# A change to a kernel

A Trainium2 kernel in raw Bass. Each change is traced through the code before it is run; then its result is given, and at the end why.

## The inputs

From the reference program:

~~~python
D_MODEL = 1024
BATCH = 1
SEQ = 1024
DEPTH = 2
DEC_BATCH = 8
DEC_SEQ = 8
PAST_LEN = 2048
PAGE_SIZE = 128
N_A_LAYERS = DEPTH // 2
N_B_LAYERS = DEPTH - N_A_LAYERS
A_HEADS = 8
A_DQK = D_MODEL // 16
A_DV = D_MODEL // A_HEADS
A_CHUNK = 64
A_F_BIAS_LO = 3.0
A_F_BIAS_HI = 6.0
B_HEADS = 8
B_D_NOPE = 128
B_D_ROPE = 64
B_D_V = 128
B_KV_RANK = D_MODEL // 4
B_Q_RANK = D_MODEL // 2
Q_BLOCK = 128
ROPE_THETA = 10000.0
ATTN_SCALE = (B_D_NOPE + B_D_ROPE) ** -0.5
N_EXPERTS = 16
N_GROUPS = 4
EXPERTS_PER_GROUP = N_EXPERTS // N_GROUPS
TOP_K = 2
D_EXPERT = D_MODEL // 2
MOE_BLOCK = 128
ALPHA = (2 * DEPTH) ** 0.25
BETA = (8 * DEPTH) ** -0.25
EPS = 1e-6
kernel_name = 'yoco_mlstm_mla_grouped_moe_decoder_step'
f32 = jnp.float32
~~~

The reference program's inputs, by name, type and shape:

~~~text
x_prompt: float32 [1, 1024, 1024]
x_sample: float32 [8, 8, 1024]
cache_latent: float32 [160, 128, 256]
cache_krope: float32 [160, 128, 64]
page_table: int32 [8, 16]
state_C: float32 [1, 8, 8, 64, 128]
state_n: float32 [1, 8, 8, 64]
state_m: float32 [1, 8, 8]
c_prompt: float32 [1, 1024]
c_sample: float32 [8, 1024]
ada_w: float32 [2, 1024, 6144]
ada_b: float32 [2, 6144]
ln_g: float32 [2, 2, 1024]
ln_b: float32 [2, 2, 1024]
a_w_in: float32 [1, 1024, 3088]
a_b_gates: float32 [1, 16]
a_norm_g: float32 [1, 1024]
a_w_out: float32 [1, 1024, 1024]
b_w_kv_a: float32 [1024, 320]
b_kv_norm_g: float32 [256]
b_w_uk: float32 [256, 8, 128]
b_w_uv: float32 [256, 8, 128]
b_w_dq: float32 [1, 1024, 512]
b_q_norm_g: float32 [1, 512]
b_w_uq: float32 [1, 512, 1536]
b_w_o: float32 [1, 1024, 1024]
router_w: float32 [1024, 16]
router_b: float32 [16]
e_w_gate: float32 [2, 16, 1024, 512]
e_w_up: float32 [2, 16, 1024, 512]
e_w_down: float32 [2, 16, 512, 1024]
~~~

## The kernel

This version passes the check below. Parts that the changes do not touch are left out, as marked.

~~~python
from contextlib import ExitStack
import numpy as np
import concourse.bass as bass
from concourse import mybir
F32 = mybir.dt.float32
F32R = mybir.dt.float32r
I32 = mybir.dt.int32
ALU = mybir.AluOpType
ACT = mybir.ActivationFunctionType
AX = mybir.AxisListType.X
P = 128
D = 1024
KD = D // P
HALF = 512
SEQ = 1024
BATCHES, STEPS = 8, 8
NSAMP = BATCHES * STEPS
N = SEQ + NSAMP
PT = SEQ // P
TILES = PT + 1
# ... lines 21 to 23 left out
AUG = DV + 1
PAIRS = H // 2
A_IN = 3072
GATES = 2 * H
# ... lines 28 to 34 left out
FE = 512
FT = FE // P
# ... lines 37 to 39 left out
SCALE = float(NOPE + ROPE) ** -0.5
NEG = -1.0e30
SHIFT1, SCALE1, GATE1, SHIFT2, SCALE2, GATE2 = range(6)
class Shared:
    pass
def rows_of(t):
    return NSAMP if t is TILES - 1 else P
def load_mods(eng, g, dst, layer, which, sample, sem):
    at = (layer * 6 + which) * D
    if not sample:
        eng.dma_start(dst[:, :], g.mods[0:1, at:at + D].broadcast_to([P, D])).then_inc(sem, 16)
    else:
        for b in range(BATCHES):
            src = g.mods[1 + b:2 + b, at:at + D].broadcast_to([STEPS, D])
            eng.dma_start(dst[b * STEPS:(b + 1) * STEPS, :], src).then_inc(sem, 16)
def stage_ada(nc, g):
    CH = 2 * 6 * D // HALF
    RING = 3
    with nc.cleanup_on_exit(), ExitStack() as ctx:
        def sb(n, s, d=F32):
            return ctx.enter_context(nc.sbuf_tensor(n, s, d))
        def sem(n):
            return nc.alloc_semaphore(f"ada_{n}")
        w = sb("ada_w_ring", [P, RING, KD * HALF])
        bias = sb("ada_bias_ring", [9, RING, HALF])
        out = sb("ada_out", [9, RING, HALF])
# ... lines 66 to 68 left out
        ps = ctx.enter_context(nc.psum_tensor("ada_ps", [P, RING, HALF], F32))
        s_c, s_exp, s_silu = sem("c_loaded"), sem("c_exp"), sem("silu_ready")
        s_w = [sem(f"w_loaded{i}") for i in range(RING)]
        s_mm, s_ev = sem("chunk_summed"), sem("chunk_out")
        s_st = [sem(f"mods_stored{i}") for i in range(RING)]
        block = ctx.enter_context(nc.Block())
        @block.sync
        def _(sp):
            sp.dma_start(c[:], g.cT).then_inc(s_c, 16)
            with sp.Fori(0, CH // RING) as i:
                for r in range(RING):
                    j = i * RING + r
                    sp.wait_ge(s_mm, j + 1)
                    sp.dma_start(w[:, r, :], g.ada_w[bass.ds(j, 1)].rearrange("o p n -> (o p) n")).then_inc(s_w[r], 16)
                    sp.wait_ge(s_ev, j + 1)
# ... lines 84 to 91 stand in the diff
            nc.scalar.activation(ex[:], c[:], ACT.Exp, scale=-1.0).then_inc(s_exp, 1)
            with act.Fori(0, CH // RING) as i:
                for r in range(RING):
                    j = i * RING + r
                    act.wait_ge(s_ev, j + 1 + RING)
                    act.dma_start(g.mods[:, bass.ds(j * HALF, HALF)], out[:, r, :]).then_inc(s_st[r], 16)
            for r in range(RING):
                act.wait_ge(s_st[r], 16 * (CH // RING) + 16)
        @block.vector
        def _(v):
# ... lines 102 to 107 left out
            v.sem_inc(s_ev, RING)
            for r in range(RING):
                v.sem_inc(s_st[r], 16)
            with v.Fori(0, CH // RING) as i:
                for r in range(RING):
                    j = i * RING + r
                    v.wait_ge(s_mm, j + 1 + RING)
                    v.wait_ge(s_w[r], 32 * i + 32)
                    v.wait_ge(s_st[r], 16 * i + 16)
                    nc.vector.tensor_tensor(out[:, r, :], ps[0:9, r, :], bias[:, r, :], ALU.add).then_inc(s_ev, 1)
        @block.tensor
        def _(pe):
            pe.sem_inc(s_mm, RING)
            pe.wait_ge(s_silu, 1)
            with pe.Fori(0, CH // RING) as i:
                for r in range(RING):
                    j = i * RING + r
                    pe.wait_ge(s_w[r], 32 * i + 32)
                    pe.wait_ge(s_ev, j + 1)
                    for k in range(KD):
                        mm = nc.tensor.matmul(ps[0:9, r, :], sc[:, k * 9:(k + 1) * 9],
# ... lines 129 to 174 stand in the diff
                nc.vector.scalar_tensor_tensor(out=h[0:n, :], in0=scale[0:n, :], scalar=1.0, in1=x,
                                               op0=ALU.add, op1=ALU.mult)
                v.drain()
                nc.vector.tensor_tensor(h[0:n, :], h[0:n, :], shift[0:n, :], ALU.add)
# ... lines 179 to 242 stand in the diff
            return ctx.enter_context(nc.sbuf_tensor(n, s, d))
        def sem(n):
            return nc.alloc_semaphore(f"g_{n}")
        bg = sb("g_bias", [P, GATES])
        mn = sb("g_min", [P, TILES, H])
        ab = sb("g_abs", [P, TILES, H])
        lf = sb("g_logf", [P, TILES, H])
        btok = sb("g_btok", [P, TILES, H])
        bh = sb("g_bh", [H, N])
        uh = sb("g_uh", [H, N])
        ca = sb("g_ca", [H, N])
        cb = sb("g_cb", [H, N])
        e3 = sb("g_e3", [H, 3, N])
# ... lines 256 to 261 left out
        psb = ctx.enter_context(nc.psum_tensor("g_psb", [P, HALF], F32))
        psh = ctx.enter_context(nc.psum_tensor("g_psh", [P, 6, HALF], F32))
        s_ld, s_ab, s_e, s_ln, s_lf, s_b, s_u, s_t = (sem(x) for x in (
            "loaded", "abs_ready", "exp_ready", "ln_ready", "logf_ready", "b_summed", "u_ready", "turned_in"))
        s_args, s_exps, s_dd, s_back, s_st, s_gates = (sem(x) for x in (
            "exp_args", "exps_ready", "decay_diag", "turned_back", "m_stored", "gates_out"))
        block = ctx.enter_context(nc.Block())
# ... lines 269 to 273 left out
        def _(sp):
            sp.dma_start(bg[:], g.a_b_gates.broadcast_to([P, GATES])).then_inc(s_ld, 16)
            sp.dma_start(mprev[:, PT:NC], g.state_mT).then_inc(s_ld, 16)
            sp.wait_ge(s_args, 1)
            sp.dma_start(g.m_out, mout[:]).then_inc(s_st, 16)
            sp.wait_ge(s_st, 16)
        @block.vector
        def _(v):
# ... lines 282 to 317 left out
            src, dst = ca, cb
            k = 1
            while k < CP:
# ... lines 321 to 328 left out
                src, dst = dst, src
# ... lines 330 to 411 left out
def stage_mlstm(nc, g):
    with nc.cleanup_on_exit(), ExitStack() as ctx:
        def sb(n, s, d=F32):
            return ctx.enter_context(nc.sbuf_tensor(n, s, d))
        def sem(n):
            return nc.alloc_semaphore(f"m_{n}")
        qkvo = sb("m_qkvo", [P, 2, A_IN])
# ... lines 419 to 431 left out
        hh = sb("m_hh", [P, H, AUG])
# ... lines 433 to 440 left out
        ps = ctx.enter_context(nc.psum_tensor("m_ps", [P, 8, HALF], F32))
# ... lines 442 to 445 left out
        s_c, s_T, s_qk, s_Md, s_A, s_E, s_S, s_P, s_kv = (sem(x) for x in (
            "side_loaded", "qk_turned", "qkT_ready", "M_diag", "exponents", "exp_ready", "scores", "weighted", "keys_values_ready"))
        s_N, s_comb, s_U, s_C, s_free, s_var, s_sd, s_gate, s_y, s_yT, s_out, s_set, s_qb, s_st, s_turning = (sem(x) for x in (
            "heads_summed", "heads_combined", "state_added", "state_ready", "slot_read", "variance",
            "deviation", "gate_ready", "y_ready", "y_turned", "y_out", "tables_set", "by_batch", "states_stored", "turning"))
        block = ctx.enter_context(nc.Block())
        @block.sync
        def _(sp):
# ... lines 454 to 456 left out
            with sp.Fori(0, PT // 2) as i:
                for par in range(2):
                    t = i * 2 + par
                    sp.wait_ge(s_free, t + 1)
                    sp.dma_start(qkvo[:, par, :], g.qkvo[bass.ds(t * P, P), :]).then_inc(s_ld[par], 16)
            sp.wait_ge(s_free, PT + 1)
            sp.dma_start(qkvo[0:NSAMP, 0, :], g.qkvo[SEQ:N, :]).then_inc(s_ld[0], 16)
# ... lines 464 to 471 left out
        def _(pe):
            T = nc.tensor
            def front(t, par, i, n, sample):
                pe.wait_ge(s_ld[par], 16 * i + 16)
                if not (isinstance(t, int) and t == 0):
                    pe.wait_ge(s_comb, 2 * t)
                    pe.sem_inc(s_turning, 1)
# ... lines 479 to 482 left out
                mm.then_inc(s_T, 1)
# ... lines 484 to 565 left out
        def _(po):
# ... lines 567 to 571 left out
            def chunk(t, par, i, n):
# ... lines 573 to 641 left out
        def _(v):
# ... lines 643 to 673 left out
            def chunk(t, n, sample, last=False):
# ... lines 675 to 753 left out
def stage_out_proj(nc, g, layer, weight):
    with nc.cleanup_on_exit(), ExitStack() as ctx:
        def sb(n, s, d=F32):
            return ctx.enter_context(nc.sbuf_tensor(f"o{layer}_{n}", s, d))
        def sem(n):
            return nc.alloc_semaphore(f"o{layer}_{n}")
# ... lines 760 to 765 left out
        gate, scale, shift = sb("gate", [P, D]), sb("scale", [P, D]), sb("shift", [P, D])
        h2 = sb("h2", [P, 2, D])
        hT = sb("hT", [P, KD, P])
        ps = ctx.enter_context(nc.psum_tensor(f"o{layer}_ps", [P, 2, D], F32))
        psT = ctx.enter_context(nc.psum_tensor(f"o{layer}_psT", [P, KD, P], F32))
        psR = ctx.enter_context(nc.psum_tensor(f"o{layer}_psR", [P, HALF], F32))
        s_w, s_ld, s_mods, s_mix, s_Y, s_read, s_var, s_sd, s_h2, s_T, s_hT, s_R, s_done, s_z = (sem(x) for x in (
            "w_loaded", "side_loaded", "mods_loaded", "mix_staged", "y_summed", "y_read", "variance", "deviation",
            "h2_ready", "h2_turned", "h2T_ready", "logits_summed", "logits_out", "zero_row"))
        s_st = [sem("h2_stored0"), sem("h2_stored1")]
        block = ctx.enter_context(nc.Block())
        @block.sync
        def _(sp):
# ... lines 779 to 784 left out
            def store(t, par, n):
                sp.wait_ge(s_h2, t + 2)
                sp.dma_start(g.h2[bass.ds(t * P, n), :], h2[0:n, par, :]).then_inc(s_st[par], 16)
# ... lines 788 to 799 left out
        def _(po):
            po.sem_inc(s_mix, 1)
            def stage(t, par, n):
                po.wait_ge(s_Y, t + 1)
                nc.gpsimd.tensor_copy(mix[:, par, :, 0:n], g.mixT[:, :, bass.ds(t * P, n)])
                po.drain()
                po.sem_inc(s_mix, 1)
            with po.Fori(0, PT // 2) as i:
                for par in range(2):
                    stage(i * 2 + par, par, P)
            stage(PT, 0, NSAMP)
        @block.tensor
        def _(pe):
# ... lines 813 to 835 left out
            slot = [0]
# ... lines 837 to 914 left out
def stage_route(nc, g, layer):
    with nc.cleanup_on_exit(), ExitStack() as ctx:
        def sb(n, s, d=F32):
            return ctx.enter_context(nc.sbuf_tensor(f"r{layer}_{n}", s, d))
        def sem(n):
            return nc.alloc_semaphore(f"r{layer}_{n}")
# ... lines 921 to 923 left out
        oh = [sb("first", sh3), sb("second", sh3)]
# ... lines 925 to 940 left out
        ps = ctx.enter_context(nc.psum_tensor(f"r{layer}_ps", [P, 2, HALF], F32))
        s_ld, s_e, s_oh, s_cnt, s_dest, s_sc = (sem(x) for x in (
            "loaded", "exp_ready", "choices", "counted", "dest_ready", "scattered"))
        block = ctx.enter_context(nc.Block())
        @block.sync
        def _(sp):
            sp.dma_start(rb[:], g.router_b.broadcast_to([P, E])).then_inc(s_ld, 16)
            sp.dma_start(ids[:], g.const["token_ids"]).then_inc(s_ld, 16)
            sp.dma_start(g.slot_token, g.const["no_token"].rearrange("s (p o) -> (s p) o", o=1)).then_inc(s_ld, 16)
        @block.scalar
        def _(act):
            nc.scalar.activation(sc[:], g.logits[:], ACT.Exp, scale=-1.0)
            act.drain()
            act.sem_inc(s_e, 1)
        @block.tensor
        def _(pe):
            pe.wait_ge(s_oh, 1)
            b2 = both[:].rearrange("p t e -> p (t e)")
            nc.tensor.matmul(ps[:, 0, 0:TILES * E], g.tri[:, 2, :], b2, start=True, stop=True)
            nc.tensor.matmul(ps[:, 1, 0:TILES * E], g.ones[:], b2, start=True, stop=True)
            pe.drain()
            pe.sem_inc(s_cnt, 1)
        @block.gpsimd
        def _(po):
            po.wait_ge(s_ld, 48)
            po.wait_ge(s_dest, 1)
            n = 0
            for k in range(2):
                for t in range(TILES):
                    r = rows_of(t)
                    nc.gpsimd.indirect_dma_start(
                        g.slot_token, bass.IndirectOffsetOnAxis(g.dest[0:r, k, t:t + 1], axis=0),
                        ids[0:r, t:t + 1], None).then_inc(s_sc, 16)
                    n += 16
            po.wait_ge(s_sc, n)
# ... lines 976 to 1090 left out
def stage_experts(nc, g, layer):
    with nc.cleanup_on_exit(), ExitStack() as ctx:
        def sb(n, s, d=F32):
            return ctx.enter_context(nc.sbuf_tensor(f"e{layer}_{n}", s, d))
        def sem(n):
            return nc.alloc_semaphore(f"e{layer}_{n}")
        UNIT = KD * FE
        PIECES = 4
        PC = UNIT // PIECES
        raw = sb("raw", [P, 3, UNIT])
        wh, wl = sb("wh", [P, 3, UNIT], F32R), sb("wl", [P, 3, UNIT], F32R)
# ... lines 1102 to 1105 left out
        hh, hl = sb("hh", [P, FT, P], F32R), sb("hl", [P, FT, P], F32R)
        y = sb("y", [P, D])
        psX = ctx.enter_context(nc.psum_tensor(f"e{layer}_psX", [P, KD, P], F32))
        psG = ctx.enter_context(nc.psum_tensor(f"e{layer}_psG", [P, 2, FE], F32))
        psH = ctx.enter_context(nc.psum_tensor(f"e{layer}_psH", [P, FT, P], F32))
        psY = ctx.enter_context(nc.psum_tensor(f"e{layer}_psY", [P, 2, HALF], F32))
        s_raw = [sem(f"weights_loaded{z}") for z in range(3)]
        s_hi = [sem(f"upper_parts{z}") for z in range(3)]
        s_lo = [sem(f"lower_parts{z}") for z in range(3)]
# ... lines 1115 to 1117 left out
        s_silu, s_hid, s_ht, s_hh, s_hl, s_out, s_st, s_fill, s_end = (sem(n) for n in (
            "silu_ready", "hidden_ready", "hidden_turned", "hT_upper", "hT_lower", "y_out", "y_stored", "unused_filled", "passed"))
        block = ctx.enter_context(nc.Block())
        def table(eng, t, at):
            most = E - 1 if t is g.slot_expert else SLOTS
            return eng.value_load(t[0:1, bass.ds(at, 1)], min_val=0, max_val=most)
        def slots(eng, body):
            used = table(eng, g.slots_used, 0)
            with eng.Fori(0, SLOTS) as b:
                with eng.If(used > b):
                    body(b)
                eng.drain()
        @block.sync
        def _(sp):
            def load(e):
                for z, src in enumerate((g.e_gate, g.e_up, g.e_down)):
                    sp.dma_start(raw[:, z, :].rearrange("p (k f) -> p k f", k=KD if z < 2 else FT),
                                 src[bass.ds(e, 1)].rearrange("o (k p) f -> p (o k) f", p=P)).then_inc(s_raw[z], 16)
            load(table(sp, g.slot_expert, 0) + layer * E)
            def slot(b):
                with sp.If(table(sp, g.slot_fresh, b + 1) > 0):
                    e = table(sp, g.slot_expert, b + 1) + layer * E
                    for z, src in enumerate((g.e_gate, g.e_up, g.e_down)):
                        sp.wait_ge(s_lo[z], b * PIECES + PIECES)
                        sp.dma_start(raw[:, z, :].rearrange("p (k f) -> p k f", k=KD if z < 2 else FT),
                                     src[bass.ds(e, 1)].rearrange("o (k p) f -> p (o k) f", p=P)
                                     ).then_inc(s_raw[z], 16)
                with sp.Else():
                    for z in range(3):
# ... lines 1147 to 1153 stand in the diff
                    with sp.If(used > b):
                        sp.sem_inc(s_fill, 16)
# ... lines 1156 to 1161 stand in the diff
            def gather(b):
                po.dma_start(tok[:], g.slot_token[bass.ds(b * P, P), :]).then_inc(s_tok, 16)
                po.wait_ge(s_tok, 16 * b + 16)
                po.sem_inc(s_ask, 1)
                nc.gpsimd.indirect_dma_start(xg[:], None, g.h2, bass.IndirectOffsetOnAxis(tok[:], axis=0)
                                             ).then_inc(s_x, 16)
            gather(0)
            def slot(b):
# ... lines 1170 to 1172 left out
            slots(po, slot)
        @block.tensor
        def _(pe):
            T = nc.tensor
            def turn(b):
                pe.wait_ge(s_x, 16 * b + 16)
                pe.sem_inc(s_end, 1)
                for k in range(KD):
                    mm = T.transpose(psX[:, k, :], xg[:, k * P:(k + 1) * P], g.ident[:])
                mm.then_inc(s_xt, 1)
            def product(out, upper, lower, z, piece, n, w, first, last):
                for i in range(n):
                    k = piece * n + i
                    cols = w(k)
                    T.matmul(out, upper[:, k, :], wh[:, z, cols], start=first and i == 0, stop=False)
                    T.matmul(out, upper[:, k, :], wl[:, z, cols], start=False, stop=False)
                    mm = T.matmul(out, lower[:, k, :], wh[:, z, cols], start=False, stop=last and i == n - 1)
                return mm
            def slot(b):
                pe.wait_ge(s_xl, b + 1)
                pe.wait_ge(s_hid, b + 1)
                for z in range(2):
                    for c in range(PIECES):
                        pe.wait_ge(s_lo[z], b * PIECES + c + 1)
# ... lines 1197 to 1205 left out
                pe.wait_ge(s_hl, b + 1)
                pe.wait_ge(s_out, b + 1)
                for c in range(PIECES):
                    pe.wait_ge(s_lo[2], b * PIECES + c + 1)
# ... lines 1210 to 1217 left out
        def _(act):
            S = nc.scalar
            def upper(z, b):
                act.wait_ge(s_raw[z], b * 16 + 16)
                for c in range(PIECES):
                    S.copy(wh[:, z, c * PC:(c + 1) * PC], raw[:, z, c * PC:(c + 1) * PC]).then_inc(s_hi[z], 1)
            def next_upper(z, b, fresh):
# ... lines 1225 to 1227 left out
                with act.Else():
                    act.sem_inc(s_hi[z], PIECES)
# ... lines 1230 to 1236 left out
            def slot(b):
                fresh = table(act, g.slot_fresh, b + 1)
                act.wait_ge(s_used[0], b + 1)
                S.activation(hid[:], psG[:, 0, :], ACT.Silu).then_inc(s_silu, 1)
                next_upper(0, b, fresh)
                act.wait_ge(s_ht, b + 1)
                S.copy(hh[:], psH[:]).then_inc(s_hh, 1)
# ... lines 1244 to 1262 left out
        def _(v):
            V = nc.vector
            def lower(z, b, pieces=range(PIECES)):
                for c in pieces:
                    v.wait_ge(s_hi[z], b * PIECES + c + 1)
                    at = slice(c * PC, (c + 1) * PC)
                    V.tensor_tensor(wl[:, z, at], raw[:, z, at], wh[:, z, at].bitcast(F32), ALU.subtract
                                    ).then_inc(s_lo[z], 1)
            def next_lower(z, b, fresh, pieces=range(PIECES)):
                with v.If(fresh > 0):
                    lower(z, b + 1, pieces)
                with v.Else():
                    v.wait_ge(s_hi[z], b * PIECES + 2 * PIECES)
                    v.sem_inc(s_lo[z], len(pieces))
                v.drain()
            def lower_x(b):
                v.wait_ge(s_xh, b + 1)
                V.tensor_tensor(xl[:], psX[:], xh[:].bitcast(F32), ALU.subtract).then_inc(s_xl, 1)
            def slot(b):
# ... lines 1282 to 1285 left out
                V.tensor_tensor(hid[:], hid[:], psG[:, 1, :], ALU.mult).then_inc(s_hid, 1)
                v.wait_ge(s_hh, b + 1)
                V.tensor_tensor(hl[:], psH[:], hh[:].bitcast(F32), ALU.subtract).then_inc(s_hl, 1)
# ... lines 1289 to 1293 left out
            for z in range(3):
                lower(z, 0)
            lower_x(0)
            slots(v, slot)
def stage_combine(nc, g, layer, last):
    with nc.cleanup_on_exit(), ExitStack() as ctx:
        def sb(n, s, d=F32):
# ... lines 1301 to 1307 stand in the diff
        ya, yb = sb("ya", [P, 2, D]), sb("yb", [P, 2, D])
        s_ld, s_mods, s_first, s_both, s_gated, s_var, s_sd, s_off, s_norm, s_x, s_st = (sem(x) for x in (
            "side_loaded", "mods_loaded", "first_weighted", "both_summed", "gated", "variance", "deviation",
            "offset_ready", "normalised", "x_ready", "y_stored"))
        s_g = [sem("rows_gathered0"), sem("rows_gathered1")]
        block = ctx.enter_context(nc.Block())
        @block.sync
        def _(sp):
            r = 2 * layer + 1
            sp.dma_start(lg[:], g.ln_g[r:r + 1, :].broadcast_to([P, D])).then_inc(s_ld, 16)
            sp.dma_start(lb[:], g.ln_b[r:r + 1, :].broadcast_to([P, D])).then_inc(s_ld, 16)
            load_mods(sp, g, gate[:, 0, :], layer, GATE2, False, s_mods)
            load_mods(sp, g, gate[:, 1, :], layer, GATE2, True, s_mods)
            if last:
                with sp.Fori(0, PT) as t:
# ... lines 1323 to 1329 left out
        def _(po):
            def gather(t):
                n, par = rows_of(t), t % 2
# ... lines 1333 to 1338 left out
            po.wait_ge(s_mods, 16 + 16 * BATCHES)
            for t in range(TILES):
                n = rows_of(t)
                po.wait_ge(s_both, t + 1)
                z = zr[0:n, t % RING, :]
# ... lines 1344 to 1347 left out
        def _(act):
            def first(t):
                n, par = rows_of(t), t % 2
                act.wait_ge(s_g[par], 32 * (t // 2) + 32)
                if t >= RING:
                    act.wait_ge(s_x, t - RING + 1)
                nc.scalar.activation(zr[0:n, t % RING, :], ya[0:n, par, :], ACT.Copy,
                                     scale=g.weight[0:n, 0, t:t + 1]).then_inc(s_first, 1)
            first(0)
# ... lines 1357 to 1370 stand in the diff
            v.wait_ge(s_ld, 32)
            def both(t):
                n, z = rows_of(t), zr[0:rows_of(t), t % RING, :]
                v.wait_ge(s_first, t + 1)
                V.scalar_tensor_tensor(out=z, in0=yb[0:n, t % 2, :], scalar=g.weight[0:n, 1, t:t + 1], in1=z,
                                       op0=ALU.mult, op1=ALU.add).then_inc(s_both, 1)
            def finish(t):
                n, z = rows_of(t), zr[0:rows_of(t), t % RING, :]
# ... lines 1379 to 1383 left out
            for t in range(TILES):
                n, par, z = rows_of(t), t % 2, zr[0:rows_of(t), t % RING, :]
# ... lines 1386 to 1390 left out
                for a in range(2):
                    V.bn_stats(stats[0:n, a, :], z[:, a * HALF:(a + 1) * HALF])
# ... lines 1393 to 1404 left out
def stage_latents(nc, g):
    with nc.cleanup_on_exit(), ExitStack() as ctx:
        def sb(n, s, d=F32):
            return ctx.enter_context(nc.sbuf_tensor(f"l_{n}", s, d))
        def sem(n):
            return nc.alloc_semaphore(f"l_{n}")
# ... lines 1411 to 1413 left out
        scale, shift = sb("scale", [P, 2, D]), sb("shift", [P, 2, D])
# ... lines 1415 to 1417 left out
        xT, hT = sb("xT", [P, KD, P]), sb("hT", [P, KD, P])
# ... lines 1419 to 1422 left out
        psT = ctx.enter_context(nc.psum_tensor("l_psT", [P, 2 * KD, P], F32))
# ... lines 1424 to 1427 left out
        s_ld, s_mods, s_h, s_T, s_xT, s_mm, s_ss, s_ms, s_sd, s_nrm, s_post, s_out = (sem(x) for x in (
            "side_loaded", "mods_loaded", "h_ready", "turned", "xT_ready", "projected", "squares_summed",
            "mean_squares", "roots", "normalised", "latents_turned", "latents_out"))
        s_st = [sem("rows_stored0"), sem("rows_stored1")]
        block = ctx.enter_context(nc.Block())
        @block.sync
        def _(sp):
# ... lines 1435 to 1442 left out
            def store(t, par, n):
                sp.wait_ge(s_nrm, t + 1)
                sp.dma_start(g.lat[bass.ds(t * P, n), :], lat[0:n, par, :]).then_inc(s_st[par], 16)
                sp.dma_start(g.krope[bass.ds(t * P, n), :], kr[0:n, par, 0, :]).then_inc(s_st[par], 16)
# ... lines 1447 to 1453 left out
        def _(pe):
            T = nc.tensor
            pe.sem_inc(s_T, 1)
            pe.wait_ge(s_ld, 80)
            def project(t, n):
                pe.wait_ge(s_h, t + 1)
# ... lines 1460 to 1464 left out
                mm.then_inc(s_T, 1)
# ... lines 1466 to 1472 left out
                mm.then_inc(s_mm, 1)
            def turn_latents(t, par, n):
# ... lines 1475 to 1480 left out
                T.transpose(psL[:, 2, 0:n], kr[0:n, par, :, :].rearrange("p a r -> p (a r)"),
                            g.ident[0:n, 0:n]).then_inc(s_post, 1)
# ... lines 1483 to 1494 left out
        def _(act):
# ... lines 1496 to 1498 left out
            def front(t, n):
                act.wait_ge(s_T, t + 2)
                if not (isinstance(t, int) and t == 0):
                    act.wait_ge(s_mm, t)
# ... lines 1503 to 1507 left out
                act.wait_ge(s_mm, t + 1)
# ... lines 1509 to 1532 left out
        def _(v):
# ... lines 1534 to 1537 left out
            v.wait_ge(s_mods, 32 + 32 * BATCHES)
            def modulate(t, n, z):
                x = g.x[0:n, bass.ds(t, 1), :].rearrange("p o d -> p (o d)")
                v.wait_ge(s_T, t + 1)
                V.tensor_copy(xrow[0:n, :], x)
                V.scalar_tensor_tensor(out=h[0:n, :], in0=scale[0:n, z, :], scalar=1.0, in1=x,
                                       op0=ALU.add, op1=ALU.mult)
                v.drain()
                V.tensor_tensor(h[0:n, :], h[0:n, :], shift[0:n, z, :], ALU.add)
                v.drain()
                v.sem_inc(s_h, 1)
# ... lines 1549 to 1588 left out
def stage_heads(nc, g):
    with nc.cleanup_on_exit(), ExitStack() as ctx:
        def sb(n, s, d=F32):
            return ctx.enter_context(nc.sbuf_tensor(f"a_{n}", s, d))
        def sem(n):
            return nc.alloc_semaphore(f"a_{n}")
# ... lines 1595 to 1605 left out
        s_c, s_w, s_job, s_ja, s_jv, s_S, s_max, s_exp, s_nrm, s_T, s_pT, s_o = (sem(x) for x in (
            "trig_loaded", "weights_loaded", "job_summed", "jobs_out_act", "jobs_out_dve", "scores", "maxima",
            "exp_ready", "weights_ready", "weights_turned", "pT_ready", "outputs_summed"))
        block = ctx.enter_context(nc.Block())
# ... lines 1610 to 1613 left out
        def _(sp):
            sp.dma_start(trig[:], g.const["trig_feat"]).then_inc(s_c, 16)
            with sp.Fori(0, H) as h:
                sp.wait_ge(s_job, JOBS * h + JOBS)
                for dst, src in ((wq[:].rearrange("p k n -> p (k n)"), g.w_uq), (wk[:].rearrange("p k n -> p (k n)"), g.w_uk),
                                 (wkT[:], g.w_ukT), (wv[:].rearrange("p k n -> p (k n)"), g.w_uv)):
                    sp.dma_start(dst, src[bass.ds(h, 1)].rearrange("o p n -> (o p) n")).then_inc(s_w, 16)
# ... lines 1621 to 1696 left out
        def _(act):
# ... lines 1698 to 1701 left out
            with act.Fori(0, H) as h:
# ... lines 1703 to 1720 left out
                def exp(i):
# ... lines 1722 to 1724 left out
                    S.activation(pb[:, par, 0:width], psS[:, par, 0:width], ACT.Exp, bias=nm[:, par:par + 1],
                                 scale=SCALE, accum_out=rsum[:, par:par + 1])
# ... lines 1727 to 1775 left out
def stage_sample(nc, g):
    NQ = H * STEPS
    with nc.cleanup_on_exit(), ExitStack() as ctx:
        def sb(n, s, d=F32):
            return ctx.enter_context(nc.sbuf_tensor(f"s_{n}", s, d))
        def sem(n):
            return nc.alloc_semaphore(f"s_{n}")
# ... lines 1783 to 1797 left out
        s_pt, s_wv, s_q, s_S, s_max, s_exp, s_nrm, s_T, s_pT, s_o, s_oS, s_fin, s_new = (sem(x) for x in (
# ... lines 1799 to 1802 left out
        s_turning = sem("turning")
        block = ctx.enter_context(nc.Block())
# ... lines 1805 to 1810 left out
        def _(sp):
            sp.dma_start(pt[:], g.page_table).then_inc(s_pt, 16)
            sp.dma_start(wv[:], g.w_uv.rearrange("h p n -> p h n")).then_inc(s_wv, 16)
            sp.wait_ge(s_pt, 16)
            with sp.Fori(0, BATCHES // 2) as i:
                for par in range(2):
                    b = i * 2 + par
                    sp.wait_ge(s_S, b + 1)
                    load_pages(sp, b, par, keys, slice(0, KW), s_keys)
# ... lines 1820 to 1842 left out
        def _(pe):
# ... lines 1844 to 1860 left out
            def turn(b):
                pe.wait_ge(s_nrm, b + 1)
                pe.wait_ge(s_oS, b + 1)
                pe.sem_inc(s_turning, 1)
                for j in range(PAGES):
                    T.transpose(psP[:, j, :], pb[:, j * PAGE:(j + 1) * PAGE], g.ident[0:NQ, 0:NQ])
                T.transpose(psO[0:STEPS, KVR:KVR + NQ], pb[:, PAST:CTX], g.ident[0:NQ, 0:NQ]).then_inc(s_T, 1)
# ... lines 1868 to 1890 left out
            pe.sem_inc(s_turning, 1)
# ... lines 1892 to 1894 left out
            mm.then_inc(s_T, 1)
# ... lines 1896 to 1903 left out
        def _(act):
# ... lines 1905 to 1907 left out
            def exp(b):
                act.wait_ge(s_max, b + 1)
                act.wait_ge(s_T, b + 1)
# ... lines 1911 to 1913 left out
            def copy_turned(b):
                act.wait_ge(s_T, b + 2)
# ... lines 1916 to 1933 left out
            act.wait_ge(s_T, BATCHES + 2)
# ... lines 1935 to 1941 left out
        def _(v):
            V = nc.vector
            v.sem_inc(s_T, 1)
# ... lines 1945 to 2037 left out
        block = ctx.enter_context(nc.Block())
        @block.sync
        def _(sp):
            for k in RESIDENT:
                t = g.resident[k]
                sp.dma_start(t[:], g.const[k]).then_inc(s, 16)
            sp.wait_ge(s, 16 * len(RESIDENT))
            sp.wait_ge(s_one, 1)
        @block.vector
        def _(v):
            nc.vector.memset(g.ones[:], 1.0)
            v.drain()
            v.sem_inc(s_one, 1)
def build(nc, ins, const, outs, stages=99):
# ... lines 2052 to 2059 left out
    g.a_w_in = ins["a_w_in"]
# ... lines 2061 to 2089 left out
    ctx = ExitStack()
    with ctx:
        def dram(n, s, d=F32):
            return nc.dram_tensor(n, s, d, kind="Internal").ap()
        def sb(n, s, d=F32):
            return ctx.enter_context(nc.sbuf_tensor(n, s, d))
        g.mods = dram("mods", [9, 12 * D])
        g.qkvo = dram("qkvo", [N, A_IN])
        g.h2 = dram("h2", [N + 1, D])
# ... lines 2099 to 2105 left out
            g.resident[k] = sb(f"c_{k}", list(shape))
        g.ident = g.resident["ident"]
        g.tri = g.resident["tri"]
        g.lmask = g.resident["lmask"]
        g.qmask = g.resident["qmask"]
        g.smask = g.resident["smask"]
        g.bmask = g.resident["bmask"]
# ... lines 2113 to 2119 stand in the diff
        g.weight = sb("weight", [P, 2, TILES])
        g.dest = sb("dest", [P, 2, TILES], I32)
        g.slot_expert = sb("slot_expert", [P, SLOTS + 1], I32)
# ... lines 2123 to 2133 stand in the diff
                        return gated.enter_context(nc.sbuf_tensor(n, s, F32))
                    g.u = gsb("u", [P, TILES, H])
                    g.factors = gsb("factors", [P, 3, TILES, H])
                    g.decay = gsb("decay", [P, H, 2 * BATCHES])
                    g.M = gsb("M", [H, N])
                    if stages >= 3:
                        stage_gates(nc, g)
                    if stages >= 4:
                        stage_mlstm(nc, g)
                if stages >= 5:
                    stage_out_proj(nc, g, 0, g.a_w_out)
        if stages >= 6:
            stage_route(nc, g, 0)
        if stages >= 7:
            stage_experts(nc, g, 0)
        if stages >= 8:
            stage_combine(nc, g, 0, stages == 8)
        with nc.sbuf_tensor("mixT1", [P, KD, N], F32) as g.mixT:
            with ExitStack() as attending:
                def asb(n, s):
                    return attending.enter_context(nc.sbuf_tensor(n, s, F32))
                g.qS = asb("qS", [P, 3, BATCHES, H, STEPS])
                g.latT = asb("latT", [P, 2, N])
                g.krT = asb("krT", [P, N])
                with nc.sbuf_tensor("cqT", [P, 4, N], F32) as g.cqT:
# ... lines 2159 to 2196 left out
~~~

## The check

Each version is built for the chip and then run in the instruction-level simulator with its race detector on. The run must end, and the outputs must be finite and agree with the reference within bounds. A version can fail by a data race, a semaphore race, a deadlock, NaN or inf, wrong values, a read of memory that it has not written, or a refusal by the build. The simulator fills memory that was never written with NaN and refuses most reads of bytes that still belong to an earlier tile.

## Change 1, to the kernel above

~~~diff
--- before.py
+++ after.py
@@ -84,8 +84,6 @@
                     sp.dma_start(bias[:, r, :], g.ada_b[bass.ds(j, 1)].broadcast_to([9, HALF])).then_inc(s_w[r], 16)
         @block.scalar
         def _(act):
-            for k in range(KD):
-                act.dma_start(g.w_in[:, k, :], g.a_w_in[k * P:(k + 1) * P, :]).then_inc(g.s_w_in, 16)
             act.dma_start(g.x[:, 0:PT, :], g.x_prompt.rearrange("(t p) d -> p t d", p=P)).then_inc(g.s_x, 16)
             act.dma_start(g.x[0:NSAMP, PT, :], g.x_sample).then_inc(g.s_x, 16)
             act.wait_ge(s_c, 16)
@@ -129,46 +127,76 @@
                                               w[:, r, k * HALF:(k + 1) * HALF], start=(k == 0), stop=(k == KD - 1))
                     mm.then_inc(s_mm, 1)
 def stage_in_proj(nc, g):
-    OUTS = A_IN // HALF
+    CHUNKS = A_IN // HALF
     with nc.cleanup_on_exit(), ExitStack() as ctx:
         def sb(n, s, d=F32):
-            return ctx.enter_context(nc.sbuf_tensor(n, s, d))
+            return ctx.enter_context(nc.sbuf_tensor(f"in_{n}", s, d))
         def sem(n):
             return nc.alloc_semaphore(f"in_{n}")
-        shift = sb("in_shift", [P, D])
-        scale = sb("in_scale", [P, D])
-        h = sb("in_h", [P, D])
-        hT = sb("in_hT", [P, 2, KD, P])
-        out = sb("in_out", [P, 2, A_IN])
+        shift, scale, h = sb("shift", [P, D]), sb("scale", [P, D]), sb("h", [P, D])
+        hh, hl = sb("h_upper", [P, KD, N], F32R), sb("h_lower", [P, KD, N], F32R)
+        raw = sb("w_raw", [P, 2, HALF])
+        wh, wl = sb("w_upper", [P, 2, KD, HALF], F32R), sb("w_lower", [P, 2, KD, HALF], F32R)
+        graw = sb("gate_raw", [P, KD, GATES])
+        gh, gl = sb("gate_upper", [P, KD, GATES], F32R), sb("gate_lower", [P, KD, GATES], F32R)
+        out = sb("out", [P, 3, HALF])
         psT = ctx.enter_context(nc.psum_tensor("in_psT", [P, KD, P], F32))
-        ps = ctx.enter_context(nc.psum_tensor("in_ps", [P, OUTS, HALF], F32))
-        s_mods, s_modfree = sem("mods_loaded"), sem("mods_used")
-        s_h, s_T, s_hT, s_mm, s_ev = sem("h_ready"), sem("h_turned"), sem("hT_ready"), sem("chunk_summed"), sem("chunk_out")
-        s_st = [sem("qkvo_stored0"), sem("qkvo_stored1")]
+        ps = ctx.enter_context(nc.psum_tensor("in_ps", [P, 3, HALF], F32))
+        psG = ctx.enter_context(nc.psum_tensor("in_psG", [P, 2, HALF], F32))
+        s_mods, s_modfree, s_gw, s_gh, s_gl, s_h, s_T, s_hh, s_hl, s_hi, s_lo, s_mm, s_ev, s_gm, s_ge = (sem(x) for x in (
+            "mods_loaded", "mods_used", "gate_weights_loaded", "gate_upper", "gate_lower", "h_ready", "h_turned",
+            "hT_upper", "hT_lower", "w_upper", "w_lower", "tile_summed", "tile_out", "gates_summed", "gates_out"))
+        s_turning = sem("turning")
+        s_raw = [sem("w_loaded0"), sem("w_loaded1")]
+        s_st = [sem("stored_even"), sem("stored_odd"), sem("stored_sample")]
         block = ctx.enter_context(nc.Block())
+        def tiles(eng, body):
+            with eng.Fori(0, PT // 2) as i:
+                for par in range(2):
+                    body(i * 2 + par, i, par, P)
+            body(PT, 0, 2, NSAMP)
         @block.sync
         def _(sp):
             load_mods(sp, g, shift, 0, SHIFT1, False, s_mods)
             load_mods(sp, g, scale, 0, SCALE1, False, s_mods)
-            def store(t, par, i, n):
-                for c in range(2):
-                    sp.wait_ge(s_ev, 7 * t + 3 * c + 3 + 7)
-                    sp.dma_start(g.qkvo[bass.ds(t * P, n), c * 1536:(c + 1) * 1536],
-                                 out[0:n, par, c * 1536:(c + 1) * 1536]).then_inc(s_st[par], 16)
-            with sp.Fori(0, PT // 2) as i:
-                for par in range(2):
-                    store(i * 2 + par, par, i, P)
-            sp.wait_ge(s_modfree, PT)
-            load_mods(sp, g, shift, 0, SHIFT1, True, s_mods)
-            load_mods(sp, g, scale, 0, SCALE1, True, s_mods)
-            store(PT, 0, PT // 2, NSAMP)
-            sp.wait_ge(s_st[0], 32 * (PT // 2 + 1) + 32)
-            sp.wait_ge(s_st[1], 32 * (PT // 2) + 32)
+            for c in range(CHUNKS):
+                def store(t, i, slot, n):
+                    if c == 0 and slot == 2:
+                        sp.wait_ge(s_modfree, PT)
+                        load_mods(sp, g, shift, 0, SHIFT1, True, s_mods)
+                        load_mods(sp, g, scale, 0, SCALE1, True, s_mods)
+                    sp.wait_ge(s_ev, TILES * c + t + 2)
+                    sp.dma_start(g.qkvo[bass.ds(t * P, n), c * HALF:(c + 1) * HALF], out[0:n, slot, :]
+                                 ).then_inc(s_st[slot], 16)
+                tiles(sp, store)
+            for slot in range(2):
+                sp.wait_ge(s_st[slot], 16 * (PT // 2) * CHUNKS + 16)
+            sp.wait_ge(s_st[2], 16 * CHUNKS + 16)
+        @block.gpsimd
+        def _(po):
+            po.dma_start(graw[:], g.a_w_in[:, A_IN:A_IN + GATES].rearrange("(k p) n -> p k n", p=P)).then_inc(s_gw, 16)
+            for c in range(CHUNKS):
+                with po.Fori(0, KD // 2) as i:
+                    for par in range(2):
+                        k = i * 2 + par
+                        po.wait_ge(s_lo, KD * c + k + 1)
+                        po.dma_start(raw[:, par, :], g.a_w_in[bass.ds(k * P, P), c * HALF:(c + 1) * HALF]
+                                     ).then_inc(s_raw[par], 16)
+        def upper(act, c, i, par):
+            act.wait_ge(s_raw[par], 16 * (KD // 2) * c + 16 * i + 16)
+            nc.scalar.copy(wh[:, c % 2, bass.ds(i * 2 + par, 1), :].rearrange("p o n -> p (o n)"), raw[:, par, :]
+                           ).then_inc(s_hi, 1)
+        def lower(v, c, i, par):
+            v.wait_ge(s_hi, KD * c + i * 2 + par + 1)
+            at = (slice(None), c % 2, bass.ds(i * 2 + par, 1), slice(None))
+            nc.vector.tensor_tensor(wl[at].rearrange("p o n -> p (o n)"), raw[:, par, :],
+                                    wh[at].rearrange("p o n -> p (o n)").bitcast(F32), ALU.subtract).then_inc(s_lo, 1)
         @block.vector
         def _(v):
             nc.vector.memset(g.gates[:], 0.0)
+            v.sem_inc(s_lo, 2)
             v.wait_ge(g.s_x, 32)
-            def tile(t, n, mods):
+            def modulate(t, n, mods):
                 v.wait_ge(s_mods, mods)
                 v.wait_ge(s_T, t + 1)
                 x = g.x[0:n, bass.ds(t, 1), :].rearrange("p o d -> p (o d)")
@@ -179,64 +207,122 @@
                 v.drain()
                 v.sem_inc(s_h, 1)
                 v.sem_inc(s_modfree, 1)
-            with v.Fori(0, PT) as t:
-                tile(t, P, 32)
-            tile(PT, NSAMP, 32 + 2 * 16 * BATCHES)
+            def lower_h(t, n):
+                v.wait_ge(s_hh, t + 1)
+                at = (slice(None), slice(None), bass.ds(t * P, n))
+                nc.vector.tensor_tensor(hl[at], psT[:, :, 0:n], hh[at].bitcast(F32), ALU.subtract).then_inc(s_hl, 1)
+            modulate(0, P, 32)
+            with v.Fori(0, KD // 2) as i:
+                for par in range(2):
+                    lower(v, 0, i, par)
+            v.wait_ge(s_gh, 1)
+            nc.vector.tensor_tensor(gl[:], graw[:], gh[:].bitcast(F32), ALU.subtract).then_inc(s_gl, 1)
+            with v.Fori(0, PT // 2 - 1) as i:
+                for par in range(2):
+                    t = i * 2 + par
+                    lower_h(t, P)
+                    modulate(t + 1, P, 32)
+                    lower(v, 1, i, par)
+            lower_h(PT - 2, P)
+            modulate(PT - 1, P, 32)
+            lower(v, 1, PT // 2 - 1, 0)
+            lower_h(PT - 1, P)
+            modulate(PT, NSAMP, 32 + 2 * 16 * BATCHES)
+            lower(v, 1, PT // 2 - 1, 1)
+            lower_h(PT, NSAMP)
+            for c in range(2, CHUNKS):
+                with v.Fori(0, KD // 2) as i:
+                    for par in range(2):
+                        lower(v, c, i, par)
         @block.tensor
         def _(pe):
+            T = nc.tensor
             pe.sem_inc(s_T, 1)
-            pe.wait_ge(g.s_w_in, 16 * KD)
-            def tile(t, par, n):
+            def turn(t, n):
                 pe.wait_ge(s_h, t + 1)
-                pe.wait_ge(s_hT, t + 1)
+                if not (isinstance(t, int) and t == 0):
+                    pe.wait_ge(s_hl, t)
+                    pe.sem_inc(s_turning, 1)
                 for k in range(KD):
-                    mm = nc.tensor.transpose(psT[:, k, 0:n], h[0:n, k * P:(k + 1) * P], g.ident[0:n, 0:n])
+                    mm = T.transpose(psT[:, k, 0:n], h[0:n, k * P:(k + 1) * P], g.ident[0:n, 0:n])
                 mm.then_inc(s_T, 1)
-                pe.wait_ge(s_hT, t + 2)
-                for c in range(OUTS):
-                    if c == 0:
-                        pe.wait_ge(s_ev, 7 * t + 7)
-                    else:
-                        pe.wait_ge(s_ev, 7 * t + c + 1)
-                    for k in range(KD):
-                        mm = nc.tensor.matmul(ps[0:n, c, :], hT[:, par, k, 0:n], g.w_in[:, k, c * HALF:(c + 1) * HALF],
-                                              start=(k == 0), stop=(k == KD - 1))
-                    mm.then_inc(s_mm, 1)
-                pe.wait_ge(s_ev, 7 * t + 1 + 7)
+            def product(dst, t, n, high, low):
                 for k in range(KD):
-                    mm = nc.tensor.matmul(ps[0:n, 0, 0:GATES], hT[:, par, k, 0:n], g.w_in[:, k, A_IN:A_IN + GATES],
-                                          start=(k == 0), stop=(k == KD - 1))
-                mm.then_inc(s_mm, 1)
-            with pe.Fori(0, PT // 2) as i:
+                    up, lw = hh[:, k, bass.ds(t * P, n)], hl[:, k, bass.ds(t * P, n)]
+                    T.matmul(dst, up, high[:, k, :], start=(k == 0), stop=False)
+                    T.matmul(dst, up, low[:, k, :], start=False, stop=False)
+                    mm = T.matmul(dst, lw, high[:, k, :], start=False, stop=(k == KD - 1))
+                return mm
+            def job(c, t, slot, n):
+                pe.wait_ge(s_ev, TILES * c + t)
+                product(ps[0:n, slot, :], t, n, wh[:, c % 2], wl[:, c % 2]).then_inc(s_mm, 1)
+            def first(t, slot, n):
+                pe.wait_ge(s_hl, t + 1)
+                job(0, t, slot, n)
+                pe.wait_ge(s_ge, t + 1)
+                product(psG[0:n, slot % 2, 0:GATES], t, n, gh, gl).then_inc(s_gm, 1)
+            turn(0, P)
+            pe.wait_ge(s_gl, 1)
+            pe.wait_ge(s_lo, KD + 2)
+            with pe.Fori(0, PT // 2 - 1) as i:
                 for par in range(2):
-                    tile(i * 2 + par, par, P)
-            tile(PT, 0, NSAMP)
+                    turn(i * 2 + par + 1, P)
+                    first(i * 2 + par, par, P)
+            turn(PT - 1, P)
+            first(PT - 2, 0, P)
+            turn(PT, NSAMP)
+            first(PT - 1, 1, P)
+            first(PT, 2, NSAMP)
+            for c in range(1, CHUNKS):
+                pe.wait_ge(s_lo, KD * (c + 1) + 2)
+                tiles(pe, lambda t, i, slot, n: job(c, t, slot, n))
         @block.scalar
         def _(act):
-            act.sem_inc(s_hT, 1)
-            act.sem_inc(s_ev, 7)
-            act.sem_inc(s_st[0], 32)
-            act.sem_inc(s_st[1], 32)
-            def turn(t, par, n):
+            act.sem_inc(s_ev, 1)
+            act.sem_inc(s_ge, 2)
+            for slot in range(3):
+                act.sem_inc(s_st[slot], 16)
+            act.wait_ge(s_gw, 16)
+            nc.scalar.copy(gh[:], graw[:]).then_inc(s_gh, 1)
+            with act.Fori(0, KD // 2) as i:
+                for par in range(2):
+                    upper(act, 0, i, par)
+            def leave(c, t, i, slot, n):
+                act.wait_ge(s_mm, TILES * c + t + 1)
+                act.wait_ge(s_st[slot], (c if slot == 2 else (PT // 2) * c + i) * 16 + 16)
+                nc.scalar.activation(out[0:n, slot, :], ps[0:n, slot, :],
+                                     ACT.Sigmoid if c >= 4 else ACT.Copy).then_inc(s_ev, 1)
+            def first(t, i, slot, n):
                 act.wait_ge(s_T, t + 2)
                 for z in range(2):
-                    cp = nc.scalar.copy(hT[:, par, z * 4:z * 4 + 4, 0:n], psT[:, z * 4:z * 4 + 4, 0:n])
+                    nc.scalar.copy(hh[:, z * 4:z * 4 + 4, bass.ds(t * P, n)], psT[:, z * 4:z * 4 + 4, 0:n])
                 act.drain()
-                act.sem_inc(s_hT, 1)
-            def tile(t, par, i, n):
-                turn(t, par, n)
-                act.wait_ge(s_st[par], 32 * i + 32)
-                for c in range(OUTS):
-                    act.wait_ge(s_mm, 7 * t + c + 1)
-                    nc.scalar.activation(out[0:n, par, c * HALF:(c + 1) * HALF], ps[0:n, c, :],
-                                         ACT.Sigmoid if c >= 4 else ACT.Copy).then_inc(s_ev, 1)
-                act.wait_ge(s_mm, 7 * t + 7)
+                act.sem_inc(s_hh, 1)
+            def second(t, i, slot, n):
+                leave(0, t, i, slot, n)
+                act.wait_ge(s_gm, t + 1)
                 nc.scalar.copy(g.gates[0:n, bass.ds(t, 1), :].rearrange("p o d -> p (o d)"),
-                               ps[0:n, 0, 0:GATES]).then_inc(s_ev, 1)
-            with act.Fori(0, PT // 2) as i:
+                               psG[0:n, slot % 2, 0:GATES]).then_inc(s_ge, 1)
+            first(0, 0, 0, P)
+            with act.Fori(0, PT // 2 - 1) as i:
                 for par in range(2):
-                    tile(i * 2 + par, par, i, P)
-            tile(PT, 0, PT // 2, NSAMP)
+                    t = i * 2 + par
+                    upper(act, 1, i, par)
+                    first(t + 1, i, par, P)
+                    second(t, i, par, P)
+            upper(act, 1, PT // 2 - 1, 0)
+            first(PT - 1, 0, 0, P)
+            second(PT - 2, PT // 2 - 1, 0, P)
+            upper(act, 1, PT // 2 - 1, 1)
+            first(PT, 0, 0, NSAMP)
+            second(PT - 1, PT // 2 - 1, 1, P)
+            second(PT, 0, 2, NSAMP)
+            for c in range(1, CHUNKS):
+                def rest(t, i, slot, n):
+                    leave(c, t, i, slot, n)
+                    if slot < 2 and c + 1 < CHUNKS:
+                        upper(act, c + 1, i, slot)
+                tiles(act, rest)
 def stage_gates(nc, g):
     with nc.cleanup_on_exit(), ExitStack() as ctx:
         def sb(n, s, d=F32):
@@ -1147,7 +1233,6 @@
                         sp.wait_ge(s_raw[z], b * 16 + 16)
                         sp.sem_inc(s_raw[z], 16)
                 sp.drain()
-            slots(sp, slot)
             if layer == 0:
                 used = table(sp, g.slots_used, 0)
                 with sp.Fori(0, SLOTS) as b:
@@ -1156,6 +1241,8 @@
                     with sp.Else():
                         sp.dma_start(g.yrows[bass.ds(b * P, P), :], g.h2[0:P, :]).then_inc(s_fill, 16)
                     sp.drain()
+            slots(sp, slot)
+            if layer == 0:
                 sp.wait_ge(s_fill, 16 * SLOTS)
         @block.gpsimd
         def _(po):
@@ -1301,7 +1388,7 @@
             return ctx.enter_context(nc.sbuf_tensor(f"c{layer}_{n}", s, d))
         def sem(n):
             return nc.alloc_semaphore(f"c{layer}_{n}")
-        RING = 3
+        RING = 4
         zr, stats = sb("z", [P, RING, D]), sb("stats", [P, 2, 6])
         mv, sd, off = sb("mv", [P, 2]), sb("sd", [P, 2]), sb("off", [P, 2])
         lg, lb, gate = sb("lg", [P, D]), sb("lb", [P, D]), sb("gate", [P, 2, D])
@@ -1357,14 +1444,14 @@
             first(1)
             for t in range(TILES):
                 n, par = rows_of(t), t % 2
+                if t + 2 < TILES:
+                    first(t + 2)
                 act.wait_ge(s_var, t + 1)
                 nc.scalar.activation(sd[0:n, par:par + 1], sd[0:n, par:par + 1], ACT.Sqrt).then_inc(s_sd, 1)
                 act.wait_ge(s_off, t + 1)
                 z = zr[0:n, t % RING, :]
                 nc.scalar.activation(z, z, ACT.Identity, bias=off[0:n, par:par + 1], scale=sd[0:n, par:par + 1]
                                      ).then_inc(s_norm, 1)
-                if t + 2 < TILES:
-                    first(t + 2)
         @block.vector
         def _(v):
             V = nc.vector
@@ -2113,7 +2200,6 @@
         g.count_down = g.resident["count_down"]
         g.count_up = g.resident["count_up"]
         g.steps = g.resident["steps"]
-        g.s_w_in = ctx.enter_context(nc.semaphore("w_in_loaded"))
         g.s_x = ctx.enter_context(nc.semaphore("x_loaded"))
         stage_constants(nc, g)
         g.logits = sb("logits", [P, TILES, E])
@@ -2123,11 +2209,10 @@
         g.slot_fresh = sb("slot_fresh", [P, SLOTS + 1], I32)
         g.slots_used = sb("slots_used", [P, 1], I32)
         with nc.sbuf_tensor("gates", [P, TILES, GATES], F32) as g.gates:
-            with nc.sbuf_tensor("w_in", [P, KD, A_IN + GATES], F32) as g.w_in:
-                if stages >= 1:
-                    stage_ada(nc, g)
-                if stages >= 2:
-                    stage_in_proj(nc, g)
+            if stages >= 1:
+                stage_ada(nc, g)
+            if stages >= 2:
+                stage_in_proj(nc, g)
             with nc.sbuf_tensor("mixT0", [P, KD, N], F32) as g.mixT:
                 with ExitStack() as gated:
                     def gsb(n, s):
~~~

### Trace

1. The diff, hunk by hunk.
- `stage_ada`, scalar: the eight `g.w_in` loads and their increments of `g.s_w_in` go; the two `g.x` loads stay.
- `stage_in_proj`, set-up and sync: new `hh/hl`, `raw`, `wh/wl`, `graw/gh/gl`, `out` (3 slots). PSUM becomes psT, ps (3 banks), psG. Semaphores are renamed, and the sync queue stores chunk by chunk.
- gpsimd: new loads of `graw` and `raw`, signalled on `s_gw` and `s_raw`.
- vector: `modulate`, `lower_h`, `lower`. PE: `turn`, `job`, `first`. Scalar: `upper`, `first`, `second`, `leave`.
- `stage_experts`, sync: the filling of unused rows moves ahead of `slots(sp, slot)`.
- `stage_combine`: `RING` 3 to 4; `first(t + 2)` moves to the head of the scalar iteration.
- `build`: `g.s_w_in` and the `w_in` tensor go.

2. Removed names. The only printed wait on `g.s_w_in` was in the old PE block, and it goes with the loads. The new weights reach SBUF through `raw` and `graw`. `v.wait_ge(g.s_x, 32)` still matches two DMAs of 16.

3. Does SBUF suffice? In bytes per partition: shift, scale, h 12288; hh, hl 2 x 34816 = 69632; raw 4096; wh, wl 2 x 32768 = 65536; gate tensors 1536; out 6144. The sum is 159232. The earlier version held `w_in` (98816) during `stage_ada` beside its rings (49152 + 6144 + 6144), 160256 before c, ex and sc. Both sit at the same nesting, so the new peak is below one that fitted. PSUM: psT 2 banks, ps 3, psG 2, that is 7 of 8. Space closes.

4. Operands. `wh`, `hh`, `gh` are written as F32R by scalar copies; `wl`, `hl`, `gl` as F32R by `tensor_tensor`. Matmul takes F32R on both sides and writes F32 PSUM, with at most 512 columns. `lower_h` has one PSUM tensor input (psT), the other being in SBUF, which the Trainium skill's PSUM page allows. GpSimd touches only DRAM and SBUF here.

5. Is the `raw` ring sound? `s_lo` starts at 2. The load of k = 2, c = 0 waits `s_lo` >= 3, one real lowering, that of k = 0, which used slot 0 and itself waited for the upper copy. For c = 1, k = 0 the wait is 9, seven lowerings, through k = 6, slot 0. For c = 5, k = 7 it is 48, so 46 lowerings, through chunk 5's k = 5. One DMA per `s_raw[par]` is in flight, and the waits `16 * 4 * c + 16 * i + 16` match. This ring closes.

6. The `wh/wl` pair. `upper(act, c + 1, i, slot)` rewrites buffer (c - 1) % 2 after `leave(c, t, ...)`, which waited `s_mm` >= 9c + t + 1. With c = 1, t = 0 that is 10, past all nine products of chunk 0. `lower` follows by `s_hi`. PE's wait `KD * (c + 1) + 2` for c = 1 is 18: 2 + 16 lowerings, chunks 0 and 1 complete. Closed.

7. psT and h. `turn(t)` waits `s_hl` >= t, so tile t - 1 has been lowered, and lowering followed `s_hh`. `modulate(t)` waits `s_T` >= t + 1; with the initial 1, turn t - 1 is complete. ps: `job(0, 2, ...)` waits `s_ev` >= 2, one leave, tile 0, same slot. psG: `first(2)` waits `s_ge` >= 3, with 2 initial, gates of tile 0 out. The memory ordering holds.

8. Who supplies the sample's mods, and when? `modulate(PT, NSAMP, 32 + 2 * 16 * BATCHES)` waits `s_mods` >= 288. The first two loads give 32. The other 256 come only from the two `load_mods(..., True, s_mods)` on the sync queue, under `if c == 0 and slot == 2`. `tiles` calls that body after the whole Fori over tiles 0 to 7. Each of those trips runs `sp.wait_ge(s_ev, TILES * c + t + 2)`: t = 0 waits 2, t = 3 waits 5, t = 6 waits 8, t = 7 waits 9.

9. When does `s_ev` reach 9? It starts at 1, and each `leave` adds 1. Tiles 0 to 6 bring it to 8; tile 7's `leave`, inside `second(PT - 1, PT // 2 - 1, 1, P)`, brings it to 9. The scalar order before it is `second(PT - 2, ...)`, `upper(act, 1, PT // 2 - 1, 1)`, `first(PT, 0, 0, NSAMP)`, and only then `second(PT - 1, ...)`. `first(PT)` opens with `act.wait_ge(s_T, t + 2)`, here 10.

10. Can `s_T` be 10 by then? It starts at 1 and each turn adds 1: turns 0 to 7 give 9. The tenth is `turn(PT, NSAMP)`, which waits `s_h` >= 9. Nine increments of `s_h` need `modulate(PT)`, which waits `s_mods` >= 288. No printed line elsewhere in the stage touches `s_mods`.

11. The cycle: sync at t = 7 waits `s_ev` 9; scalar in `first(8)` waits `s_T` 10; PE in `turn(8)` waits `s_h` 9; vector in `modulate(8)` waits `s_mods` 288; the increments sit behind sync's own wait. PE's order closes it a second time: `turn(PT, NSAMP)` stands before `first(PT - 1, 1, P)`, so tile 7's product, `s_mm` = 8, is not issued either. `sp.wait_ge(s_modfree, PT)` would be met, since `modulate(7)` has run, but sync does not arrive at it.

12. Do the engines get that far? Vector: `modulate(0)`, eight lowerings, gates, then pairs `lower_h(t)`, `modulate(t + 1)`, `lower(1, ...)`. Scalar supplies `s_hh` in `first(t)` and chunk 1's `s_hi` before `first(t + 1)`. For t = 0: scalar has done `first(0)` and upper(1, 0); vector does `lower_h(0)` and `modulate(1)`; PE turns 1 and then runs `first(0)`. Nothing blocks, and a middle trip repeats this. Stores for tiles 0 to 6 go out. The stall is met at the tail on every schedule.

13. Experts: the fill writes `yrows` of unused blocks and reads `h2`, both independent of `slots`; the final wait on `s_fill` stays. The weight loads inside `slots(sp, slot)` merely start later.

14. Combine: `first(t + 2)` with `RING` 4 waits `s_x` >= t - 1, so tile t - 2, the last user of slot (t + 2) % 4, is finished. That needs `s_norm` t - 1, issued two scalar iterations earlier. The gather order in pool's left-out lines cannot be checked, but this stage comes later.

15. Weighing: rings, banks and operands close on the printed lines. The one fault is certain: the sample's mods are queued behind the store of tile 7, whose result the scalar and tensor queues produce only after turning the sample tile that needs those mods. The forecast is a deadlock in `stage_in_proj`.

Verdict before the run: it deadlocks (chance of passing: 2 in 100).

### Result

The version was refused by the build.

~~~text
AssertionError: a register-held lhsT / LDWEIGHTS address is not supported with float32r operands
  line 270, in _: first(i * 2 + par, par, P)
  line 261, in first: job(0, t, slot, n)
  line 258, in job: product(ps[0:n, slot, :], t, n, wh[:, c % 2], wl[:, c % 2]).then_inc(s_mm, 1)
  line 252, in product: T.matmul(dst, up, high[:, k, :], start=(k == 0), stop=False)
~~~

## Trying a fix

The message names `T.matmul(dst, up, high[:, k, :], ...)`, reached from `first(i * 2 + par, par, P)`. Change 1 made `hh` and `hl` F32R and slices them with `bass.ds(t * P, n)`. Under `pe.Fori`, `t` holds a register, and so does the address of the lhsT, `up` or `lw`. The gate product and `tiles(pe, ...)`, which repeats `job` for chunks 1 to 5, share the slip. Python loops on the tensor queue make `t` a constant and keep whole-sequence `hh/hl`; a fixed staging slot would need further copies. The trace's steps 8 to 11 found a second fault, still present: the sample's mods stand behind tile 7's store. Loading them just before that store, after tile 6's, cures it; sync then needs constant `t` in chunk 0.

~~~diff
--- before.py
+++ after.py
@@ -162,5 +162,5 @@
             for c in range(CHUNKS):
                 def store(t, i, slot, n):
-                    if c == 0 and slot == 2:
+                    if c == 0 and t == PT - 1:
                         sp.wait_ge(s_modfree, PT)
                         load_mods(sp, g, shift, 0, SHIFT1, True, s_mods)
@@ -169,5 +169,9 @@
                     sp.dma_start(g.qkvo[bass.ds(t * P, n), c * HALF:(c + 1) * HALF], out[0:n, slot, :]
                                  ).then_inc(s_st[slot], 16)
-                tiles(sp, store)
+                if c == 0:
+                    for t in range(TILES):
+                        store(t, t // 2, 2 if t == PT else t % 2, rows_of(t))
+                else:
+                    tiles(sp, store)
             for slot in range(2):
                 sp.wait_ge(s_st[slot], 16 * (PT // 2) * CHUNKS + 16)
@@ -265,5 +269,5 @@
             pe.wait_ge(s_gl, 1)
             pe.wait_ge(s_lo, KD + 2)
-            with pe.Fori(0, PT // 2 - 1) as i:
+            for i in range(PT // 2 - 1):
                 for par in range(2):
                     turn(i * 2 + par + 1, P)
@@ -276,5 +280,6 @@
             for c in range(1, CHUNKS):
                 pe.wait_ge(s_lo, KD * (c + 1) + 2)
-                tiles(pe, lambda t, i, slot, n: job(c, t, slot, n))
+                for t in range(TILES):
+                    job(c, t, 2 if t == PT else t % 2, rows_of(t))
         @block.scalar
         def _(act):
~~~

Every F32R lhsT now has a constant address, while the waits keep their values. Before the sample's mods, sync needs only `s_ev` 8, from tile 6's `leave`, and `s_modfree` 8, from `modulate(7)`; neither depends on the sample. Then `modulate(PT)` gets 288, `turn(PT)` follows, and tile 7 can leave. The unrolled tensor queue grows to about 1500 matmuls. Remaining risks are another F32R build rule, a semaphore race, and the left-out gather lines in the combine. A pass is likelier than not. Chance of passing: 75 in 100.

The patched version passed the check.

The run passed, so the constant lhsT addresses cure the refusal, and the patched build ended without a deadlock; it was not run on a chip. No run tested the earlier load of the sample's mods alone. The price is a longer, unrolled tensor queue and an unrolled chunk 0 on sync. The sample's mods could also be loaded on the gpsimd queue, on a semaphore of their own that `modulate(PT)` waits for, after chunk 1's weights and a wait for `s_modfree` 8.

## Why change 1 failed

The deciding rule comes from the message: with float32r operands the builder wants a constant address for lhsT. The moving operand is not the cause, since `high[:, k, :]` is fixed in Python.

Before the change the in-projection used `hT[:, par, k, 0:n]`, static and F32. `stage_experts` uses `upper[:, k, :]`, float32r but static.

The second fault, read from the code and never met by a run, has its own rule: a load must not stand in its queue behind a wait that can be released only after work that needs that load. Here the wait is for tile 7's `leave`, which the scalar queue issues only after `first(PT, 0, 0, NSAMP)`.

On a chip. The build refuses this version, so no program exists and nothing reaches a chip.

The trace in hindsight. Step 4 is false, and step 15, which rests on it, is false in part. Step 4 says "Matmul takes F32R on both sides" and closes operand legality on dtype, memory and column count. It assumed without checking that a register-held address from `bass.ds` is as legal for lhsT as a constant one. The printed code showed the new combination: `hh` declared `F32R`, `bass.ds(t * P, n)` in its slice, and `t` from a `Fori`.

The deadlock of steps 8 to 11 recounts correctly, but no run reached it, because the build stops earlier. Step 15 was therefore wrong to call it the one fault, to say that the operands close and to forecast a run that ends in a deadlock.

To carry over. When a change moves matmuls to float32r operands, check, apart from dtype and shape, whether the lhsT address depends on a register, such as the variable of a `Fori`, because this builder refuses a register-held lhsT address for float32r.
